# A change to a kernel

A Trainium2 kernel in raw Bass. Each change is traced through the code before it is run; then its result is given, and at the end why.

## The inputs

From the reference program:

~~~python
D_MODEL = 1024
BATCH = 1
SEQ = 512
DEPTH = 2
MEM_LEN = 256
D_FF = 2816
CONV_CH = 256
CONV_W = 31
SC_CH = 256
SC_W = 3
N_HEADS = 8
HEAD_DIM = 64
ATT_W = N_HEADS * HEAD_DIM
IDX_HEADS = 4
IDX_DIM = 64
TOPK_MAX = 256
Q_BLOCK = 128
ROPE_THETA = 10000.0
XA_HEADS = 4
XA_DIM = D_MODEL // XA_HEADS
MIX_W = CONV_CH + SC_CH + ATT_W
SPLIT_SIZES = (CONV_CH, CONV_CH,
               SC_CH, SC_CH, SC_CH,
               ATT_W, ATT_W, ATT_W,
               IDX_HEADS * IDX_DIM, IDX_DIM, IDX_HEADS)
N_IN = sum(SPLIT_SIZES)
SPLIT_POINTS = tuple(int(v) for v in np.cumsum(SPLIT_SIZES)[:-1])
IDX_SCALE = (IDX_HEADS ** -0.5) * (IDX_DIM ** -0.5)
RET_HEADS = 4
RET_QK_DIM = 64
RET_V_DIM = 128
RET_CHUNK = 128
DIFF_HEADS = 4
DIFF_HEAD_DIM = 64
DIFF_V_DIM = 2 * DIFF_HEAD_DIM
FFN_HIDDEN = ((int(math.ceil(8 * D_MODEL / 3)) + 255) // 256) * 256
NORM_EPS = 1e-6
RET_Q_W = RET_HEADS * RET_QK_DIM
RET_V_W = RET_HEADS * RET_V_DIM
DIFF_V_W = DIFF_HEADS * DIFF_V_DIM
def setup_inputs(seed=0):
    out = dict(first_inputs(seed))
    for name, value in second_inputs(seed + 1).items():
        if name != "x":
            out[name + "_2"] = value
    return out
def setup_inputs(seed=0):
    import zlib
    import numpy as np
    out = dict(_drawn_inputs(seed))
    spreads = {}
    factors = {'ffn1_norm': 3.291,
     'conf_ln_g': 4.903,
     'conf_ln_b': 4.841,
     'xa_norm': 8.0,
     'mem_norm': 8.0,
     'ffn2_norm': 5.337,
     'final_norm': 3.314,
     'ret_norm_2': 17.005,
     'diff_norm_2': 12.894,
     'ffn_norm_2': 2.979,
     'final_norm_2': 8.119}
    for name, (base, spread) in spreads.items():
        noise = np.random.default_rng([zlib.crc32(name.encode()), seed]).standard_normal(out[name].shape)
        drawn = base * np.exp(spread * noise) if base else spread * noise
        out[name] = __import__('jax').numpy.asarray(drawn.astype(out[name].dtype))
    for name, factor in factors.items():
        out[name] = (out[name] * factor).astype(out[name].dtype)
    return out
~~~

## The kernel

This version passes the check below. Parts that the changes do not touch are left out, as marked.

~~~python
import math
from contextlib import ExitStack, contextmanager
import numpy as np
import concourse.bass as bass
from concourse import mybir
F32 = mybir.dt.float32
F32R = mybir.dt.float32r
I32 = mybir.dt.int32
ACT = mybir.ActivationFunctionType
ALU = mybir.AluOpType
AX_X = mybir.AxisListType.X
P = 128
S = 512
D = 1024
F = 2816
KT = D // P
NQ = S // P
MEM = 256
RING = 4
CH = KT * P
BIG = 1e30
TAKEN = -3e38
EPS = 1e-6
LN_EPS = 1e-5
TAPS, SC_TAPS = 31, 3
TOPK = 128
ROUNDS = TOPK // 8
PAD, SC_PAD = TAPS - 1, SC_TAPS - 1
MADE, ADDED = 2 * TAPS, 2 * TAPS - 2
LOG_GAMMA = [math.log(1.0 - 2.0 ** (-5 - h)) for h in range(4)]
SLOPE = [2.0 ** (-8.0 * (h + 1) / 4) for h in range(4)]
LAM_INIT = [0.8 - 0.6 * math.exp(-0.3 * m) for m in range(2)]
TWO_PI = (6.28125, 0.0019350051879882812, 2 * math.pi - 6.28125 - 0.0019350051879882812)
ROUND = 1.5 * 2 ** 23
C_ID, C_ONE, C_ROT, C_DIST, C_NEG, C_DEC, C_BIG, C_INV = 0, 128, 256, 384, 896, 1408, 1920, 2048
C_N = C_INV + 1
G_FFN1, G_FINAL, G_MIX, G_XA, G_MEM, G_FFN2, G_ATTN2, G_FINAL2, G_FFNN2 = 0, 16, 24, 40, 56, 72, 88, 104, 112
G_DW, G_DWB = 128, 252
G_JOINT = 280
G_LNG, G_LNB, G_SC, G_RET, G_DIF = 256, 260, 264, 276, 278
G_N = 3 * P
# ... lines 42 to 45 left out
C_AV, C_AG, C_BG, C_CG, C_BH, C_Q, C_K, C_V = 3, 5, 7, 9, 11, 13, 17, 21
IN2 = [12, 16, 20, 21, 13, 17, 22, 23, 14, 18, 0, 2, 15, 19, 4, 5, 1, 3, 6, 7, 8, 9, 10, 11]
D_Q, D_K, D_V = [0, 4, 8, 12], [1, 5, 9, 13], [2, 6]
R_Q, R_K, R_V, R_G = [10, 16], [11, 17], [14, 18], 20
VALUES2 = [c + e for c in D_V + R_V for e in range(2)]
ITEM0 = 4
R_SLOTS = [12, 13, 14, 15, 18, 19, 20, 21]
R_HEADS = {16: (0, 1), 22: (2, 3)}
R_BACK = {20: (0, 1)}
F_GROUPS = [(0, 8), (8, 8), (16, 6)]
F_TILES = F // P
N_FFN = 2 * F_TILES + KT * len(F_GROUPS)
O_MIX = N_FFN
O_OUT = O_MIX + len(IN1)
O_WQ = O_OUT + 8
O_KV = O_WQ + 8
O_WO = O_KV + 16
# ... lines 63 to 68 left out
FREE = -1
L2_AT = [2 * N_L1, 2 * N_L1 + N_L2]
assert all((n + c) % RING < 3 for n in L2_AT for c in D_V + R_V)
LAG = 3
ROPES, SCORES1, TRANS1, PV1, PVMM1 = 11, 32, 48, 12, 8
TAP_STEPS = range(7, 24)
def taps_at(c):
    n = len(TAP_STEPS)
    return range((c - TAP_STEPS[0]) * MADE // n, (c - TAP_STEPS[0] + 1) * MADE // n) if c in TAP_STEPS else range(0)
ROUNDS_AT = [0] * 3 + [2, 2, 1, 3, 3, 4, 3, 3, 3] + [2] * 9 + [2, 1, 1]
LATE_ROUNDS = [0, 1, 1]
assert sum(ROUNDS_AT) + sum(LATE_ROUNDS) == 3 * ROUNDS
def rounds_before(p):
    return sum(ROUNDS_AT[:p])
WTILES = [0, 128, 384, 768]
def constants():
    c = np.zeros((P, C_N), np.float32)
    p = np.arange(P)[:, None]
    m = np.arange(S)[None, :]
    c[:, C_ID:C_ID + P] = np.eye(P)
    for j in range(P):
        c[j + 32 if j % 64 < 32 else j - 32, C_ROT + j] = -1.0 if j % 64 < 32 else 1.0
    dist = 384 + p - m
    c[:, C_DIST:C_DIST + S] = dist
    c[:, C_NEG:C_NEG + S] = np.where(dist >= 0, 0.0, -BIG)
    c[:, C_DEC:C_DEC + S] = np.where(m - p >= 0, m - p, 1e9)
    c[:, C_BIG:C_BIG + P] = np.where(np.arange(P)[None, :] <= p, 0.0, BIG)
    inv = (10000.0 ** (-np.arange(0, 64, 2) / 64)).astype(np.float32)
    c[:, C_INV] = inv[np.arange(P) % 32]
    c[:, C_ONE:C_ONE + P] = 1.0
    return c
class At:
    def __init__(self, base, i=0):
        self.base, self.i = base, i
        self.slot, self.no, self.turn = base % RING, base + 4 * i, base // RING + i
    def plus(self, c):
        return At(self.base + c, self.i)
def swapped(n, c):
    return c if (n - c % 2) % RING < 3 else c ^ 1
class Chain:
    def __init__(self, sem):
        self.sem, self.base, self.k = sem, 0, 0
    def done(self, eng, ins):
        ins.then_inc(self.sem, 1)
        self.k += 1
        eng.wait_ge(self.sem, self.base + self.k)
    @contextmanager
    def loop(self, eng, start, end, per):
        base, k = self.base, self.k
        with eng.Fori(start, end) as i:
            self.base = base + (i - start) * per
            yield i
            assert self.k == k + per, f"per should be {self.k - k}"
        self.base, self.k = base, k + per * (end - start)
def two_blocks(nc, A, out):
    ctx = ExitStack()
    with ctx:
        def sb(name, shape, dt=F32):
            return ctx.enter_context(nc.sbuf_tensor(name, shape, dt))
        def sem(name):
            return ctx.enter_context(nc.semaphore(name))
# ... lines 130 to 138 left out
        with ExitStack() as operands:
            u_hi, u_lo, h_hi, h_lo = (
                operands.enter_context(nc.sbuf_tensor(n, [P, KT * S], F32R)) for n in ("u_hi", "u_lo", "h_hi", "h_lo"))
        spare = sb("spare", [P, 4 * KT * S])
        U_HI, U_LO, H_HI = 0, KT, 2 * KT
        bank = [ctx.enter_context(nc.psum_tensor(f"bank{i}", [P, S], F32)) for i in range(8)]
        def from_slot(n):
            return [bank[(n + i) % RING] for i in range(RING)] + bank[RING:]
        def two_slots(w, p, k):
            slots = slice(p.slot, p.slot + 2) if p.slot < 3 else slice(0, RING, 3)
            return w[:, slots, k * P:(k + 1) * P]
        def block_at(p, t, banks=None):
            o = banks[t // 2] if banks else bank[(p.slot + t // 2) % RING]
            return o[:, t % 2 * 2 * P:t % 2 * 2 * P + 2 * P]
        def view(at, n):
            return mem[:, at:at + n]
        def tile(t, k, n=1):
            if isinstance(k, int):
                return t[:, k * S:(k + n) * S]
            return t[:, bass.ds(k * S, n * S)]
        def col(k):
            return par[:, k:k + 1] if isinstance(k, int) else par[:, bass.ds(k, 1)]
        def f32(ap):
            return ap.bitcast(F32)
# ... lines 163 to 165 left out
        y_buf = [view(13572, S), view(14084, S)]
        square, diag = y_buf
        rope_t = view(14596, S)
        sumsq = rope_t
        conv = [view(15108, S), view(15620, S)]
        gate_t, tanh_t, up_t = view(0, S), view(S, S), view(2 * S, S)
        pair_s = [[tile(spare, U_HI + 2 * b + i) for i in range(2)] for b in range(4)]
        px = [tile(spare, U_HI + 4 + i)[:, 0:MEM] for i in range(4)]
        q_t, k_t, v_t = view(0, 2048), view(2048, 2048), view(4096, 2048)
        work = [view(6144 + WTILES[t], P * (t + 1)) for t in range(NQ)]
        pt = [[view(7424 + 1664 * i, 2048) for i in range(2)],
              [spare[:, U_LO * S + 1664 * i:U_LO * S + 1664 * i + 2048] for i in range(2)]]
        q_idx = [view(7424 + S * h, S) for h in range(2)]
        a_pad = [view(9472 + (PAD + S) * i, PAD + S) for i in range(2)]
        k_idx = view(10556, S)
        tap_t = [tile(spare, H_HI + 6 + i) for i in (0, 1, KT, KT + 1)]
        rot_c, rot_s, rstd_2 = (tile(spare, H_HI + i) for i in (4, 5, KT + 4))
        relu_t = [view(8448 + S * i, S) for i in range(2)]
        c_pad = [view(11520 + (SC_PAD + S) * i, SC_PAD + S) for i in range(2)]
        b_gate = [view(12548 + S * i, S) for i in range(2)]
        yb_t = [view(10752, S), b_gate[0]]
        qx = view(0, 4096)
        km, vm = view(4096, 2048), view(6144, 2048)
        mem_in = view(8192, 2048)
        ptx = [view(10240 + 1024 * i, 1024) for i in range(2)]
        dq_t, dk_t, dv_t = view(0, 1024), view(1024, 1024), view(2048, 2048)
# ... lines 192 to 213 left out
        var, inv = small[:, 24:28], small[:, 28:32]
# ... lines 215 to 224 left out
        D_BANK = ((4, 5), (0, 1))
        V_BANK = (7, 4)
        R_BANK = (6, 5)
        I_BANK = (4, 5, 6, 7)
        S_BANK, T_BANK = (4, 5, 3), (6, 7)
# ... lines 230 to 234 left out
        rounded = sem("rounded")
        split = sem("split")
        tiles = sem("tiles")
        taken = sem("taken")
        u_rounded, u_ready = sem("u_rounded"), sem("u_ready")
        sq_sum = sem("sq_sum")
        stat_mm, stat_var, stat_inv, stat_diag, stat_bc, rstd_set = (
            sem(n) for n in ("stat_mm", "stat_var", "stat_inv", "stat_diag", "stat_bc", "rstd_set"))
        x_set, x_tr = sem("x_set"), sem("x_tr")
        par_tr, par_set, tab_set, pool_set = sem("par_tr"), sem("par_set"), sem("tab_set"), sem("pool_set")
        tab_sin = sem("tab_sin")
        f_tanh, f_prod, f_rounded, f_ready = sem("f_tanh"), sem("f_prod"), sem("f_rounded"), sem("f_ready")
        rot_mm, roped = sem("rot_mm"), sem("roped")
        k_low = sem("k_low")
        wi_tr, wi_set = sem("wi_tr"), sem("wi_set")
        idx_mm, idx_relu, idx_add = sem("idx_mm"), sem("idx_relu"), sem("idx_add")
        pads, a_tanh, a_glu = sem("pads"), sem("a_tanh"), sem("a_glu")
        tap_made, tap_added = sem("tap_made"), sem("tap_added")
        y_made, y_rounded, y_ready = sem("y_made"), sem("y_rounded"), sem("y_ready")
        v_mm, v_set = sem("v_mm"), sem("v_set")
        ln_mean, ln_cent, ln_sq, ln_mm, ln_v, ln_i, ln_d, ln_bc, ln_y, ln_z, ln_t = (
            sem(n) for n in ("ln_mean", "ln_cent", "ln_sq", "ln_mm", "ln_v", "ln_i", "ln_d", "ln_bc", "ln_y", "ln_z", "ln_t"))
        masked = sem("masked")
        s_mm, s_min, p_exp, p_norm, t_mm, t_set, pv_mm = (
            sem(n) for n in ("s_mm", "s_min", "p_exp", "p_norm", "t_mm", "t_set", "pv_mm"))
# ... lines 260 to 269 left out
        W = {n: A[n].rearrange("l (k p) n -> l p k n", p=P) for n in (
# ... lines 271 to 274 left out
        def _(sp_e):
            def load(p, w, l, k0, kn, c, width=P):
                sp_e.wait_ge(split, p.no + 1)
                dst = raw[:, p.slot, 0:kn * P].rearrange("p (k n) -> p k n", n=P)[:, :, 0:width]
                cols = slice(c, c + width) if isinstance(c, int) else bass.ds(c, width)
                sp_e.dma_start(dst, w[l, :, k0:k0 + kn, cols]).then_inc(raw_in[p.slot], 16)
            def load_ffn(n, l, gate, up, down, ahead=0):
                for f0, fn in F_GROUPS:
                    with sp_e.Fori(0 if f0 else ahead, fn // 2) as i:
                        for j in range(4):
                            load(At(n + j, i), W[up if j % 2 else gate], l, 0, KT, (i * 2 + (f0 + j // 2)) * P)
                    n = n + 2 * fn
                    with sp_e.Fori(0, 2) as i:
                        for j in range(4):
                            load(At(n + j, i), W[down], l, f0, fn, (i * 4 + j) * P)
                    n = n + 8
            def load_plain(n, l, name, chunks, first=0, values=False):
                with sp_e.Fori(0, chunks // 4) as i:
                    for j in range(4):
                        load(At(n + j, i), W[name], l, 0, KT, (i * 4 + (first + (swapped(n + j, j) if values else j))) * P)
# ... lines 295 to 319 left out
            for l in range(2):
                n = L1_AT[l]
                load_ffn(n, l, "ffn1_w_gate", "ffn1_w_up", "ffn1_w_down", ahead=1 - l)
                for c in range(N_IN1):
                    first, width = IN1[c if c < C_V else C_V + swapped(n + O_MIX + c, c - C_V)]
                    load(At(n + O_MIX + c), W["w_in"], l, 0, KT, first, width)
                    if c == 9:
                        sp_e.wait_ge(roped, ROPES * l + 1)
                        sp_e.dma_start(k_idx[64:P, :], k_idx[0:64, :]).then_inc(k_low, 16)
                load_plain(n + O_OUT, l, "w_out", 8)
# ... lines 330 to 348 left out
        def _(pe):
            mm = nc.tensor.matmul
            def chunk(p, rhs_hi, rhs_lo, kn=KT, last=None, n=S, ks=None, order=None, to=None, after=None):
                order = order or range(kn)
                ks = ks or order
# ... lines 354 to 371 left out
            def stat(q):
                pe.wait_ge(sq_sum, 8 * q)
                for t in range(NQ):
                    ins = mm(bank[7][:, t:t + 1], sumsq[:, t * P:(t + 1) * P], one, start=True, stop=True)
                if q == 8:
                    for t in range(NQ):
                        ins = mm(bank[7][:, NQ + t:NQ + t + 1], j_sum[:, t * P:(t + 1) * P], one, start=True, stop=True)
                ins.then_inc(stat_mm, 1)
            def spread(q):
                pe.wait_ge(stat_diag, q + 1)
                mm(bank[7][:, :], ones, diag, start=True, stop=True).then_inc(stat_bc, 1)
            def first_two(p, q, j, **kw):
                last = (u_ready, 8 * q + 8)
                if j == 0:
                    pe.wait_ge(u_ready, 8 * q + 6)
                chunk(p, u_hi, u_lo, last=last if j == 0 else None)
                if j == 0 and q and q != 8:
                    stat(q)
                if j == 1 and q and q != 8:
                    spread(q)
            def result_transpose(k):
                pe.wait_ge(z_rounded, k + 1)
                if k >= 2:
                    pe.wait_ge(x_set, 16 + k - 1)
                for t in range(NQ):
                    ins = nc.tensor.transpose(bank[4 + k % 2][:, t * P:(t + 1) * P], z_in[:, k * S + t * P:k * S + (t + 1) * P], ident)
                ins.then_inc(x_tr, 1)
# ... lines 399 to 432 left out
            def plain(at, chunks, hi, lo, n=S, last=None):
                if last is not None:
                    pe.wait_ge(last[0], last[1] - 2)
                    for j in range(4):
                        chunk(At(at + j), hi, lo, n=n, last=last if j == 0 else None)
                with pe.Fori(0 if last is None else 1, chunks // 4) as i:
                    for j in range(4):
                        chunk(At(at + j, i), hi, lo, n=n)
            def rotate(r0, r, n, src, rows=P):
                pe.wait_ge(taken, n + RING + 1)
                if r >= 2:
                    pe.wait_ge(roped, r0 + r - 1)
                mm(bank[R_BANK[r % 2]][0:rows, :], rot[0:rows, 0:rows], src[0:rows, :], start=True, stop=True).then_inc(rot_mm, 1)
            def transposes(e, src, blocks, to, width=P):
                for j in range(blocks):
                    ins = nc.tensor.transpose(bank[to][:, j * P:(j + 1) * P], src[:, j * P:(j + 1) * P], ident)
                ins.then_inc(e, 1)
            def values(p, hi, lo, blocks, outs, last, n=S, after=None):
# ... lines 451 to 456 left out
                for t, o in zip(blocks, outs):
# ... lines 458 to 464 left out
                    elif t == 1:
                        ins.then_inc(v_mm, 1)
            def values_half(n, c, hi, lo, to=None, after=None):
                p, blocks = At(n - c % 2), (2, 3) if c % 2 else (0, 1)
                values(p, hi, lo, blocks, [block_at(p, t, to) for t in blocks], NQ - 1, after=after)
# ... lines 470 to 480 left out
            for l in range(2):
                L = L1_AT[l]
# ... lines 483 to 485 left out
                for c in range(N_IN1):
# ... lines 487 to 489 left out
                        chunk(At(n0 + c), u_hi, u_lo)
                    else:
                        values_half(n0 + c, c - C_V, u_hi, u_lo)
                    p = c - 1
                    if p == 1:
                        rotate(r0, 0, n0, y_buf[0], 64)
                        for t in range(NQ):
                            ins = nc.tensor.transpose(bank[7][:, 4 * t:4 * t + 4], y_buf[0][64:68, t * P:(t + 1) * P],
                                                      const[64:68, C_ID + 64:C_ID + 68])
                        ins.then_inc(wi_tr, 1)
                    if 1 <= p < 3:
                        rotate(r0, p, n0 + p, y_buf[p % 2])
                    if C_Q <= p < C_V:
                        rotate(r0, 3 + p - C_Q, n0 + p, y_buf[p % 2])
                    if p == 3:
                        pe.wait_ge(roped, r0 + 3)
                        pe.wait_ge(k_low, 16 * (l + 1))
                    if 3 <= p < 6:
                        for i in range(4 * p - 12, 4 * p - 8):
                            t, h = 1 + i // 4, i % 4
                            rows = slice(64 * (h % 2), 64 * (h % 2) + 64)
                            if i >= 4:
                                pe.wait_ge(idx_relu, 12 * l + i - 3)
                            mm(bank[I_BANK[i % 4]][:, 0:P * (t + 1)], q_idx[h // 2][rows, t * P:(t + 1) * P],
                               k_idx[rows, 0:P * (t + 1)], start=True, stop=True).then_inc(idx_mm, 1)
                s0, t0 = SCORES1 * l, TRANS1 * l
                pe.wait_ge(roped, r0 + ROPES)
                pe.wait_ge(taken, n0 + N_IN1 + RING)
                pe.wait_ge(v_set, 10 * l + 6)
                def pv_pair(c):
                    pe.wait_ge(t_set, t0 + 8 * c + 8)
                    if c:
                        pe.wait_ge(o_ready, PV1 * l + c)
                    for j in range(NQ):
                        for e in range(2):
                            at = j * S + 64 * (2 * c + e)
                            ins = mm(turned[2][64 * e:64 * e + 64, j * P:S], v_t[:, at:at + 64],
                                     pt[c % 2][e][:, j * S:j * 3 * P + S], start=j == 0, stop=j == NQ - 1)
                    ins.then_inc(pv_mm, 1)
# ... lines 529 to 584 left out
                s0, t0 = SCORES1 * l + 16, TRANS1 * l + 32
                pe.wait_ge(taken, n0 + 8 + RING)
                pe.wait_ge(v_set, 10 * l + 10)
                for i in range(16 + LAG + 2):
# ... lines 589 to 614 left out
            for l in range(2):
                L = L2_AT[l]
# ... lines 617 to 620 left out
                def free_bank(c):
                    if c < 12:
                        return None
                    if c in (R_V[0] + 2, R_V[1] + 2):
                        pe.wait_ge(v_set, v0 + 8 + 3 * R_V.index(c - 2))
                        return FREE
                    return L + (c - 4 if c < 14 else c - 2)
                def blocks_of(c):
                    pe.wait_ge(taken, L + c + RING + 1)
                def d_scores(i):
                    h, t = divmod(i, NQ)
                    if t == 0:
                        blocks_of(D_K[h])
                    if i:
                        pe.wait_ge(s_min, s0 + i)
                    at = h % 2 * S
                    for j in range(2):
                        rows = slice(64 * j, 64 * j + 64)
                        ins = mm(bank[4 + j][:, 0:P * (t + 1)], dq_t[rows, at + t * P:at + (t + 1) * P],
                                 dk_t[rows, at:at + P * (t + 1)], start=True, stop=True)
                    ins.then_inc(s_mm, 1)
                def d_transposes(i):
                    pe.wait_ge(p_norm, s0 + i + 1)
                    if i:
                        pe.wait_ge(t_set, t0 + i)
                    if i == 0:
                        blocks_of(4)
                    if i >= 6 and i % 4 == 2:
                        pe.wait_ge(o_ready, o0 + (i - 6) // 4 + 1)
                    transposes(t_mm, d_s[i % 4][0], i % 4 + 1, 6)
# ... lines 651 to 664 left out
                def d_back(h):
                    pe.wait_ge(d_scaled, 4 * l + h + 1)
                    pe.wait_ge(t_set, t0 + min(4 * h + 6, 16))
                    transposes(d_tr, d_z, NQ, 6)
# ... lines 669 to 681 left out
                def r_values(h):
                    e, x_ = divmod(h, 2)
                    pe.wait_ge(r_dec, 8 * l + 4 * e + 4)
                    blocks_of(R_V[e] + 1)
                    pe.wait_ge(v_set, v0 + 6 + 3 * (e + 1))
                    for t in range(NQ):
                        for j in range(t + 1):
                            ins = mm(r_bank[x_][:, t * P:(t + 1) * P], sd[x_][j][:, (t - j) * P:(t - j + 1) * P],
                                     rv_t[:, j * S + h * P:j * S + (h + 1) * P], start=j == 0, stop=j == t)
                    ins.then_inc(rpv_mm, 1)
                def r_back(h):
                    pe.wait_ge(r_scaled, 4 * l + h + 1)
                    pe.wait_ge(s_min, s0 + 16)
                    if h >= 2:
                        pe.wait_ge(r_out, 4 * l + h - 1)
                    transposes(r_tr, r_z[h % 2], NQ, 4 + h % 2)
# ... lines 698 to 733 left out
                def some(c, ks):
                    chunk(At(n0 + c), h_hi, h_lo, ks=ks, order=order)
# ... lines 736 to 759 left out
        def _(act):
            a = nc.scalar.activation
            chain = Chain(chain_a)
            def round_weights(p, ahead=RING):
                act.wait_ge(raw_in[p.slot], (p.turn + (1 + ahead // 4)) * 16)
                if ahead:
                    act.wait_ge(tiles, p.no + 1)
                a(w_hi[:, p.slot, :], raw[:, p.slot, :], ACT.Copy).then_inc(rounded, 1)
            def finish(q, k, gain):
                a(tile(u_hi, k), tile(x, k), ACT.Copy, scale=col(gain)).then_inc(u_rounded, 1)
            def keep_rstd(q):
                act.wait_ge(stat_bc, q + 1)
                a(rstd[:, :], bank[7][:, :], ACT.Copy).then_inc(rstd_set, 1)
            def step(p, more=True):
                if more:
                    round_weights(p)
            def ffn(n, q, f, gain, more=True, joint=False):
                for g, (f0, fn) in enumerate(F_GROUPS):
                    def pair(p, f_at, h_at):
                        step(p)
                        act.wait_ge(taken, p.no + RING + 1)
                        a(tanh_t, gate_t, ACT.Tanh, scale=0.5).then_inc(f_tanh, 1)
                        step(p.plus(1))
                        act.wait_ge(f_prod, F_TILES * f + f_at + 1)
                        a(tile(h_hi, h_at), gate_t, ACT.Copy).then_inc(f_rounded, 1)
# ... lines 785 to 799 left out
                    def down(p, k, more):
                        step(p, more)
                        if end:
                            act.wait_ge(taken, p.no + RING + 1)
                            finish(q + 1, k, gain + k)
                        if end and joint:
                            a(tile(j_sq, k), tile(x, k), ACT.Square, scale=col(G_FINAL + k)).then_inc(j_squared, 1)
# ... lines 807 to 816 left out
            def plain_finish(n, q, gain):
                with act.Fori(0, 2) as i:
                    for j in range(4):
                        step(At(n + j, i))
                        act.wait_ge(taken, At(n + j, i).no + RING + 1)
                        finish(q, i * 4 + j, i * 4 + (gain + j))
            def values_stored(v0, n, c, dst, scales, to=None, more=True):
                p = At(n - c % 2)
                if c % 2:
                    act.wait_ge(tiles, p.no + 2)
                else:
                    act.wait_ge(v_mm, v0 + c // 2 + 1)
                for t in (2,) if c % 2 else (0, 1):
                    at = t * S + c // 2 * 2 * P
                    a(dst[:, at:at + 2 * P], block_at(p, t, to), ACT.Copy, scale=scales[:, t:t + 1]).then_inc(v_set, 1)
                if c % 2 and more:
                    step(p)
                    step(p.plus(1))
# ... lines 835 to 854 left out
            for l in range(2):
                L = L1_AT[l]
# ... lines 857 to 859 left out
                for c in range(N_IN1):
                    if c < C_V:
                        step(At(n0 + c))
                    if c == 1:
                        keep_rstd(q)
                    p = c - 1
                    if 3 <= p < 6:
                        for i in range(4 * p - 12, 4 * p - 8):
                            act.wait_ge(idx_mm, 12 * l + i + 1)
                            if i >= 2:
                                act.wait_ge(idx_add, 12 * l + i - 1)
                            n = P * (i // 4 + 2)
                            a(relu_t[i % 2][:, 0:n], bank[I_BANK[i % 4]][:, 0:n], ACT.Relu).then_inc(idx_relu, 1)
                    if c in (C_AG, C_AG + 1):
                        act.wait_ge(taken, n0 + c + RING + 1)
                        a(y_buf[c % 2], y_buf[c % 2], ACT.Tanh, scale=0.5).then_inc(a_tanh, 1)
                    for n in taps_at(c):
                        i, j = n % 2, n // 2
                        if n < 2:
                            act.wait_ge(a_glu, 4 * l + i + 1)
                        if n >= 6:
                            act.wait_ge(tap_added, ADDED * l + n - 5)
                        w, src = col(G_DW + 2 * (TAPS * l + j) + i), a_pad[i][:, j:j + S]
                        if j == 0:
                            ins = a(conv[i], src, ACT.Identity, scale=w, bias=col(G_DWB + 2 * l + i))
                        else:
# ... lines 886 to 890 left out
                for i in range(16 + LAG + 3):
# ... lines 892 to 915 left out
                    if i in (10, 11):
# ... lines 917 to 920 left out
                        act.wait_ge(ln_z, 2 * l + c + 1)
                        a(y_buf[c], conv[c], ACT.Tanh, scale=0.5).then_inc(ln_t, 1)
                    if i in (12, 13):
                        c = i - 12
# ... lines 925 to 975 left out
            for l in range(2):
                L = L2_AT[l]
# ... lines 978 to 981 left out
                def decays(e):
                    if e:
                        act.wait_ge(r_dec, 8 * l + 4)
                    for x_ in range(2):
                        a(decay_t[x_], const[:, C_DEC:C_DEC + S], ACT.Exp, scale=LOG_GAMMA[2 * e + x_]).then_inc(dec_set, 1)
                def squares(src, junk, sums, e):
                    for t in range(NQ):
                        ins = a(junk[:, t * P:(t + 1) * P], src[:, t * P:(t + 1) * P], ACT.Square, accum_out=sums[:, t:t + 1])
                    ins.then_inc(e, 1)
                def scale_tokens(dst, src, by, e):
                    for t in range(NQ):
                        ins = a(dst[:, t * P:(t + 1) * P], src[:, t * P:(t + 1) * P], ACT.Copy, scale=by[:, t:t + 1])
                    ins.then_inc(e, 1)
                def d_copy(i):
                    act.wait_ge(t_mm, t0 + i + 1)
                    if i >= 4:
                        act.wait_ge(pv_mm, pv0 + i - 3)
                    a(d_pt[i % 4], bank[6][:, 0:P * (i % 4 + 1)], ACT.Copy).then_inc(t_set, 1)
                def d_exp(i):
                    act.wait_ge(s_min, s0 + i + 1)
                    for j in range(2):
                        p_ = d_s[i % 4][j]
                        ins = a(p_, p_, ACT.Exp, bias=neg_max[2 * (i % 4) + j], scale=-1.0, accum_out=row_sum[2 * (i % 4) + j])
                    ins.then_inc(p_exp, 1)
                def r_scale(h):
                    act.wait_ge(r_inv_set, 2 * l + h // 2 + 1)
                    scale_tokens(r_z[h % 2], turned[2 + h % 2], r_var[:, 4 * h:4 * h + 4], r_scaled)
                def r_copy(h):
                    act.wait_ge(r_tr, 4 * l + h + 1)
                    a(z_t[h], bank[4 + h % 2][:, :], ACT.Copy, scale=col(G_RET + l)).then_inc(r_out, 1)
                def r_round(h):
                    act.wait_ge(r_gated, 4 * l + h + 1)
                    a(tile(h_hi, h), z_t[h], ACT.Copy).then_inc(r_rounded, 1)
# ... lines 1015 to 1073 left out
            for t in range(2):
                yt = y_out[:, t * D:(t + 1) * D]
                a(yt, yt, ACT.Copy, scale=inv[:, t:t + 1]).then_inc(y_scaled[t], 1)
        @block.vector
        def _(v):
            tt, ts, stt = nc.vector.tensor_tensor, nc.vector.tensor_scalar, nc.vector.scalar_tensor_tensor
            chain = Chain(chain_v)
            def rest_of_weights(p, ahead=RING):
                v.wait_ge(rounded, p.no + ahead + 1)
                tt(w_lo[:, p.slot, :], raw[:, p.slot, :], f32(w_hi[:, p.slot, :]), ALU.subtract).then_inc(split, 1)
            def rest(dst_hi, dst_lo, src, scale, e):
                stt(dst_lo, src, scale, f32(dst_hi), ALU.mult, ALU.subtract).then_inc(e, 1)
            def scaled(dst, p, factor=1.0, src=None):
                v.wait_ge(tiles, p.no + 1)
                stt(dst, (src or bank[p.slot])[:, :], factor, rstd[:, :], ALU.mult, ALU.mult).then_inc(taken, 1)
            def values_taken(v0, n, c, dst, scales, to=None, more=True):
                p, at = At(n - 1), 3 * S + c // 2 * 2 * P
                v.wait_ge(tiles, p.no + 2)
                v.wait_ge(v_set, v0 + c // 2 * 3 + 3)
                ts(dst[:, at:at + 2 * P], block_at(p, 3, to), scales[:, 3:4], None, ALU.mult).then_inc(taken, 2)
                if more:
                    rest_of_weights(p)
                    rest_of_weights(p.plus(1))
            def make_diag(values, to, e):
                for t in range(NQ):
                    ins = ts(to[:, t * P:(t + 1) * P], ident, values[:, t:t + 1], None, ALU.mult)
                ins.then_inc(e, 1)
# ... lines 1101 to 1115 left out
            def finish(q, k, gain):
                v.wait_ge(u_rounded, k + 8 * q + 1)
                rest(tile(u_hi, k), tile(u_lo, k), tile(x, k), col(gain), u_ready)
            def residual(p, k, factor):
                v.wait_ge(tiles, p.no + 1)
                stt(tile(x, k), bank[p.slot][:, :], factor, tile(x, k), ALU.mult, ALU.add).then_inc(taken, 1)
            def result(k):
                v.wait_ge(x_tr, 8 + k + 1)
                nc.vector.tensor_copy(y_out.rearrange("p (t d) -> p t d", t=NQ)[:, :, k * P:(k + 1) * P],
                                      bank[4 + k % 2][:, :].rearrange("p (t n) -> p t n", n=P)).then_inc(x_set, 1)
            def ffn(n, q, f, gain, factor, more=True):
                for g, (f0, fn) in enumerate(F_GROUPS):
                    def gate(p, f_at):
                        if f_at is not None:
                            v.wait_ge(f_ready, F_TILES * f + (f_at - 1) + 1)
                        v.wait_ge(tiles, p.no + 1)
                        tt(gate_t, bank[p.slot][:, :], rstd[:, :], ALU.mult).then_inc(taken, 1)
                    def up(p, f_at, h_at):
                        v.wait_ge(tiles, p.no + 1)
                        tt(up_t, bank[p.slot][:, :], rstd[:, :], ALU.mult).then_inc(taken, 1)
                        v.wait_ge(f_tanh, F_TILES * f + f_at + 1)
                        chain.done(v, stt(gate_t, tanh_t, 1.0, gate_t, ALU.add, ALU.mult))
                        tt(gate_t, gate_t, up_t, ALU.mult).then_inc(f_prod, 1)
                        rest_of_weights(p)
                        v.wait_ge(f_rounded, F_TILES * f + f_at + 1)
                        rest(tile(h_hi, h_at), tile(h_lo, h_at), gate_t, 1.0, f_ready)
# ... lines 1142 to 1175 left out
            def plain_finish(n, q, gain):
                with v.Fori(0, 2) as i:
                    for j in range(4):
                        residual(At(n + j, i), i * 4 + j, 1.0)
                        rest_of_weights(At(n + j, i))
                        finish(q, i * 4 + j, i * 4 + (gain + j))
            def normalise(i, p, s_at):
                v.wait_ge(p_exp, s_at + 1)
                chain.done(v, nc.vector.reciprocal(row_inv[i % 4], row_sum[i % 4]))
                ts(p, p, row_inv[i % 4], None, ALU.mult).then_inc(p_norm, 1)
# ... lines 1186 to 1194 left out
            v.wait_ge(x_squared, NQ)
            ts(var, var, 1.0 / D, EPS, ALU.mult, ALU.add).then_inc(stat_var, 1)
            v.wait_ge(stat_inv, 1)
            make_diag(inv, diag, stat_diag)
# ... lines 1199 to 1204 left out
            chain.done(v, stt(ang, turns, -TWO_PI[1], ang, ALU.mult, ALU.add))
            stt(cos_t[:, :], turns, -TWO_PI[2], ang, ALU.mult, ALU.add).then_inc(tab_set, 1)
            v.wait_ge(tab_sin, 1)
            chain.done(v, stt(cos_t[:, :], sin_t[:, :], -2.0, sin_t[:, :], ALU.mult, ALU.mult))
            chain.done(v, ts(cos_t[:, :], cos_t[:, :], 1.0, None, ALU.add))
            stt(sin_t[:, :], sin_t[:, :], 2.0, cos_half, ALU.mult, ALU.mult).then_inc(tab_set, 1)
            for i in range(2):
                pr = lam_in[:, 2 * i * P:(2 * i + 1) * P]
# ... lines 1213 to 1229 left out
            for l in range(2):
                L = L1_AT[l]
                turned = from_slot(L + O_OUT)
                ffn(L, 4 * l, 2 * l, G_MIX + 8 * l, 0.25)
                n0, q, r0 = L + O_MIX, 4 * l + 1, ROPES * l
                def rotary(p, dst, factor=1.0, rows=P):
                    at = At(n0 + p)
                    v.wait_ge(tiles, at.no + 1)
                    tt(y_buf[p % 2][0:rows, :], bank[at.slot][0:rows, :], rot_s[0:rows, :], ALU.mult)
                    if rows < P:
                        tt(y_buf[0][64:68, :], bank[at.slot][64:68, :], rstd[64:68, :], ALU.mult)
                    stt(dst[0:rows, :], bank[at.slot][0:rows, :], factor, rot_c[0:rows, :], ALU.mult, ALU.mult).then_inc(taken, 1)
                def combine(r, p, dst, factor=1.0, rows=P):
                    v.wait_ge(rot_mm, r0 + r + 1)
                    v.wait_ge(taken, n0 + p + RING + 1)
                    stt(dst[0:rows, :], bank[R_BANK[r % 2]][0:rows, :], factor, dst[0:rows, :], ALU.mult, ALU.add).then_inc(roped, 1)
                def top_rounds(first, last):
                    for n in range(first, min(last, 3 * ROUNDS)):
                        w = work[1 + n // ROUNDS]
                        chain.done(v, nc.vector.max(max8, w))
                        chain.done(v, nc.vector.match_replace(w, max8, w, TAKEN))
                def take(c):
                    at = At(n0 + c)
                    if c == 0:
                        rotary(0, k_idx, rows=64)
                    elif c < C_AV:
                        rotary(c, q_idx[c - 1])
                    elif c < C_AG:
                        if c == C_AV:
                            v.wait_ge(pads, l + 1)
                        scaled(a_pad[c - C_AV][:, PAD:], at)
                    elif c < C_BG:
                        scaled(y_buf[c % 2], at)
                    elif c < C_CG:
                        scaled(b_gate[c - C_BG], at)
                    elif c < C_BH:
                        if c == C_CG:
                            for i in range(2):
                                chain.done(v, nc.vector.memset(c_pad[i][:, 0:SC_PAD], 0.0))
                        v.wait_ge(tiles, at.no + 1)
                        tt(c_pad[c - C_CG][:, SC_PAD:], bank[at.slot][:, :], rstd_2, ALU.mult).then_inc(taken, 1)
                    elif c < C_Q:
                        v.wait_ge(tiles, at.no + 1)
                        v.wait_ge(taken, n0 + C_CG + c - C_BH + RING + 1)
                        cp = c_pad[c - C_BH][:, SC_PAD:]
                        tt(cp, bank[at.slot][:, :], cp, ALU.mult).then_inc(taken, 1)
                    elif c < C_K:
                        rotary(c, tile(q_t, c - C_Q), -0.125)
                    elif c < C_V:
                        rotary(c, tile(k_t, c - C_K))
                def rounds():
                    top_rounds(rounds_before(p), rounds_before(p + 1))
                for c in range(N_IN1):
                    if c == 0:
                        rest_of_weights(At(n0))
                        norm_scale(q)
                        continue
                    if c == 1:
                        v.wait_ge(rstd_set, q + 1)
                        tt(rot_s, rstd[:, :], sin_t[:, :], ALU.mult)
                        tt(rstd_2, rstd[:, :], rstd[:, :], ALU.mult)
                        chain.done(v, tt(rot_c, rstd[:, :], cos_t[:, :], ALU.mult))
                        take(0)
                    if c == 2:
                        combine(0, 0, k_idx, rows=64)
                        v.wait_ge(wi_tr, l + 1)
                        ts(w_idx, bank[7][:, 0:16], 1.0 / 16, None, ALU.mult).then_inc(wi_set, 1)
                    if c < C_V:
                        take(c)
                        rest_of_weights(At(n0 + c))
                    elif (c - C_V) % 2:
                        values_taken(10 * l, n0 + c, c - C_V, v_t, inv)
                    p = c - 1
                    if 1 <= p < 3:
                        combine(p, p, q_idx[p - 1])
                    if p == 3:
                        v.wait_ge(wi_set, l + 1)
                    if 3 <= p < 6:
                        for i in range(4 * p - 12, 4 * p - 8):
                            t, h = 1 + i // 4, i % 4
                            v.wait_ge(idx_relu, 12 * l + i + 1)
                            if h:
                                v.wait_ge(idx_add, 12 * l + i)
                            n = P * (t + 1)
                            base = work[t] if h else const[:, C_NEG + S - n:C_NEG + S]
                            stt(work[t], relu_t[i % 2][:, 0:n], w_idx[:, 4 * t + h:4 * t + h + 1], base, ALU.mult, ALU.add)\
                                .then_inc(idx_add, 1)
                        v.wait_ge(idx_add, 12 * l + 4 * p - 8)
                    if p in (C_AG, C_AG + 1):
                        i = p - C_AG
                        v.wait_ge(a_tanh, 2 * l + i + 1)
                        ap = a_pad[i][:, PAD:]
                        stt(ap, y_buf[p % 2], 1.0, ap, ALU.add, ALU.mult).then_inc(a_glu, 1)
                        v.wait_ge(a_glu, 4 * l + i + 1)
                    if C_Q <= p < C_K:
                        combine(3 + p - C_Q, p, tile(q_t, p - C_Q), -0.125)
                    if C_K <= p < C_V:
                        combine(3 + p - C_Q, p, tile(k_t, p - C_K))
                    if p >= 3:
                        rounds()
                def mask_of(t):
                    ts(work[t], work[t], TAKEN / 2, BIG, ALU.is_gt, ALU.mult).then_inc(masked, 1)
                mask_of(1)
                mask_of(2)
                s0, t0 = SCORES1 * l, TRANS1 * l
                for i in range(16 + LAG + 4):
                    if i < 16:
                        t, b = i % 4, i % 4
                        n = P * (t + 1)
                        v.wait_ge(s_mm, s0 + i + 1)
# ... lines 1340 to 1366 left out
                    if i in (1, 2):
                        c = i - 1
                        if c == 0:
                            v.wait_ge(taken, n0 + C_Q + RING)
                        g = G_SC + 2 * SC_TAPS * l + c
                        chain.done(v, ts(yb_t[c], c_pad[c][:, 0:S], col(g), None, ALU.mult))
# ... lines 1373 to 1381 left out
                    if i == 5:
                        v.wait_ge(ln_mean, l + 1)
                        for c in range(2):
                            stt(conv[c], turned[3][:, :], -1.0 / 256, conv[c], ALU.mult, ALU.add).then_inc(ln_cent, 1)
                    if i == 7:
                        v.wait_ge(ln_mm, l + 1)
                        ts(ln_var, turned[3][:, 0:NQ], 1.0 / 256, LN_EPS, ALU.mult, ALU.add).then_inc(ln_v, 1)
                    if i == 8:
                        v.wait_ge(ln_i, l + 1)
# ... lines 1391 to 1395 left out
                    if i in (12, 13):
                        c = i - 12
                        v.wait_ge(ln_t, 2 * l + c + 1)
                        stt(conv[c], y_buf[c], 1.0, conv[c], ALU.add, ALU.mult).then_inc(a_glu, 1)
                    if i in (14, 15):
                        c = i - 14
# ... lines 1402 to 1456 left out
            for l in range(2):
                L = L2_AT[l]
# ... lines 1459 to 1463 left out
                def take2(c):
                    at, src = At(L + c), bank[6] if c == 4 else turned[c % 4] if c < 12 else x_bank[c % 2]
                    if c in D_Q:
                        scaled(tile(dq_t, D_Q.index(c) % 2), at, -0.125, src)
                    elif c in D_K:
                        scaled(tile(dk_t, D_K.index(c) % 2), at, 1.0, src)
                    elif c in R_Q:
                        scaled(tile(rq_t, R_Q.index(c)), at, 1.0, src)
                    elif c in R_K:
                        scaled(tile(rk_t, R_K.index(c)), at, 0.125, src)
                    else:
                        scaled(gate_s[c - R_G], at, 1.0, src)
# ... lines 1476 to 1488 left out
                def d_normalise(i):
                    b = i % 4
                    p0, p1 = d_s[b]
                    r0_, r1_ = row_inv[2 * b], row_inv[2 * b + 1]
                    v.wait_ge(p_exp, s0 + i + 1)
                    chain.done(v, nc.vector.reciprocal(small[:, 16 + 2 * b:18 + 2 * b], small[:, 8 + 2 * b:10 + 2 * b]))
                    chain.done(v, ts(r1_, r1_, neg_lam[:, l:l + 1], None, ALU.mult))
                    chain.done(v, ts(p1, p1, r1_, None, ALU.mult))
                    stt(p0, p0, r0_, p1, ALU.mult, ALU.add).then_inc(p_norm, 1)
                def r_decay(r):
                    e, j = divmod(r, NQ)
                    if j == 0:
                        v.wait_ge(dec_set, 4 * l + 2 * e + 2)
                        if e:
                            v.wait_ge(rpv_mm, 4 * l + 2)
                    v.wait_ge(r_mm, 8 * l + r + 1)
                    for x_ in range(2):
                        ins = tt(sd[x_][j], r_bank[x_][:, 0:S - j * P], decay_t[x_][:, 0:S - j * P], ALU.mult)
                    ins.then_inc(r_dec, 1)
                def variance(sums, e):
                    ts(sums, sums, 1.0 / P, EPS, ALU.mult, ALU.add).then_inc(e, 1)
                def gate(h):
                    v.wait_ge(g_tanh, 4 * l + h + 1)
                    chain.done(v, stt(gate_s[h], tanh_g[h % 2], 1.0, gate_s[h], ALU.add, ALU.mult))
                def gated(h):
                    v.wait_ge(r_out, 4 * l + h + 1)
                    stt(z_t[h], z_t[h], 0.5, gate_s[h], ALU.mult, ALU.mult).then_inc(r_gated, 1)
                def r_rest(h):
                    v.wait_ge(r_rounded, 4 * l + h + 1)
                    rest(tile(h_hi, h), tile(h_lo, h), z_t[h], 1.0, r_ready)
                for c in range(24):
# ... lines 1520 to 1543 left out
                    if l == 0 and 4 <= c < 12:
                        k = c - 4
                        if k == 0:
                            v.wait_ge(j_set, 1)
                        stt(tile(x, k), tile(x, k), col(G_FINAL + k), j_scale, ALU.mult, ALU.mult).then_inc(x_set, 1)
                    if c - 1 >= R_G:
                        gate(c - 1 - R_G)
# ... lines 1551 to 1576 left out
            v.wait_ge(stat_mm, 12)
            ts(var, bank[7][:, 0:NQ], 1.0 / D, EPS, ALU.mult, ALU.add).then_inc(stat_var, 1)
            v.wait_ge(stat_inv, 13)
            v.wait_ge(x_set, 24)
            for t in range(2, NQ):
                yt = y_out[:, t * D:(t + 1) * D]
                ts(yt, yt, inv[:, t:t + 1], None, ALU.mult).then_inc(y_scaled[t], 1)
        @block.gpsimd
        def _(pool):
            tt, ts = nc.gpsimd.tensor_tensor, nc.gpsimd.tensor_scalar
            chain = Chain(chain_p)
            def add_square(k):
                chain.done(pool, tt(square, tile(x, k), tile(x, k), ALU.mult))
                tt(sumsq, sumsq, square, ALU.add).then_inc(sq_sum, 1)
            def clear_sum():
                chain.done(pool, nc.gpsimd.memset(sumsq, 0.0))
# ... lines 1593 to 1607 left out
            def norm_inv(q):
                pool.wait_ge(stat_var, q + 1)
                if q == 8:
                    chain.done(pool, tt(j_inv, j_var, minus_half[:, 0:NQ], ALU.pow))
                tt(inv, var, minus_half[:, 0:NQ], ALU.pow).then_inc(stat_inv, 1)
            nc.gpsimd.memset(par_in[:, 2 * P:3 * P], 0.0).then_inc(pool_set, 1)
            nc.gpsimd.memset(minus_half, -0.5).then_inc(pool_set, 1)
# ... lines 1615 to 1617 left out
            for l in range(2):
                L = L1_AT[l]
# ... lines 1620 to 1648 left out
            for l in range(2):
                L = L2_AT[l]
# ... lines 1651 to 1653 left out
                def power(var_, c, ready, count, e):
                    pool.wait_ge(ready, count)
                    tt(var_[:, c], var_[:, c], minus_half[:, c], ALU.pow).then_inc(e, 1)
# ... lines 1657 to 1666 left out
INPUTS = [
# ... lines 1668 to 1673 left out
def kernel(**inputs):
    import concourse.bacc as bacc
    from concourse.bass_utils import run_bass_kernel_spmd as run
    nc = bacc.Bacc("TRN2", target_bir_lowering=False, num_devices=1)
    arrays = {f"in_{name}": np.ascontiguousarray(inputs[name]) for name in INPUTS}
    arrays["in_consts"] = constants()
    aps = {name[3:]: nc.dram_tensor(name, a.shape, mybir.dt.from_np(a.dtype), kind="ExternalInput").ap()
           for name, a in arrays.items()}
    out = nc.dram_tensor("out", (1, S, D), F32, kind="ExternalOutput").ap()
    two_blocks(nc, aps, out)
    r = run(nc, [arrays], core_ids=[0])
    return r.results[0]["out"]
~~~

## The check

Each version is built for the chip and then run in the instruction-level simulator with its race detector on. The run must end, and the outputs must be finite and agree with the reference within bounds. A version can fail by a data race, a semaphore race, a deadlock, NaN or inf, wrong values, a read of memory that it has not written, or a refusal by the build. The simulator fills memory that was never written with NaN and refuses most reads of bytes that still belong to an earlier tile. The race detector takes semaphore waits and drains, with what follows from them, as order. Queue order serves between TensorE's matmuls and transposes, except in the row-tile case below; on another engine it does not order a compute instruction's write after an earlier compute instruction's read, whatever the distance. It also counts as data races, when nothing orders them, two engines on one PSUM bank and 32-partition quadrant, reads included; two matmuls from different row tiles of one tiling mode into one bank and quadrant; and two Pool instructions in which different Q7 cores both read or both write the same 16 partitions, the cores being counted from each operand's start partition. A wait on an engine's compute instruction covers its earlier compute instructions. Most reads of SBUF or PSUM bytes last written under another tensor's name are refused, padding included.

## Change 1, to the kernel above

~~~diff
--- before.py
+++ after.py
@@ -87,14 +87,14 @@
     m = np.arange(S)[None, :]
     c[:, C_ID:C_ID + P] = np.eye(P)
     for j in range(P):
-        c[j + 32 if j % 64 < 32 else j - 32, C_ROT + j] = -1.0 if j % 64 < 32 else 1.0
+        c[j + 32 if j % 64 < 32 else j - 32, C_ROT + j] = 1.0
     dist = 384 + p - m
     c[:, C_DIST:C_DIST + S] = dist
     c[:, C_NEG:C_NEG + S] = np.where(dist >= 0, 0.0, -BIG)
     c[:, C_DEC:C_DEC + S] = np.where(m - p >= 0, m - p, 1e9)
     c[:, C_BIG:C_BIG + P] = np.where(np.arange(P)[None, :] <= p, 0.0, BIG)
     inv = (10000.0 ** (-np.arange(0, 64, 2) / 64)).astype(np.float32)
-    c[:, C_INV] = inv[np.arange(P) % 32]
+    c[:, C_INV] = inv[np.arange(P) % 32] * np.where(np.arange(P) % 64 < 32, 1.0, -1.0)
     c[:, C_ONE:C_ONE + P] = 1.0
     return c
 class At:
@@ -176,6 +176,7 @@
         pt = [[view(7424 + 1664 * i, 2048) for i in range(2)],
               [spare[:, U_LO * S + 1664 * i:U_LO * S + 1664 * i + 2048] for i in range(2)]]
         q_idx = [view(7424 + S * h, S) for h in range(2)]
+        halves = q_idx
         a_pad = [view(9472 + (PAD + S) * i, PAD + S) for i in range(2)]
         k_idx = view(10556, S)
         tap_t = [tile(spare, H_HI + 6 + i) for i in (0, 1, KT, KT + 1)]
@@ -244,7 +245,7 @@
         par_tr, par_set, tab_set, pool_set = sem("par_tr"), sem("par_set"), sem("tab_set"), sem("pool_set")
         tab_sin = sem("tab_sin")
         f_tanh, f_prod, f_rounded, f_ready = sem("f_tanh"), sem("f_prod"), sem("f_rounded"), sem("f_ready")
-        rot_mm, roped = sem("rot_mm"), sem("roped")
+        rot_mm, roped, changed = sem("rot_mm"), sem("roped"), [sem(f"changed{i}") for i in range(2)]
         k_low = sem("k_low")
         wi_tr, wi_set = sem("wi_tr"), sem("wi_set")
         idx_mm, idx_relu, idx_add = sem("idx_mm"), sem("idx_relu"), sem("idx_add")
@@ -499,8 +500,6 @@
                         ins.then_inc(wi_tr, 1)
                     if 1 <= p < 3:
                         rotate(r0, p, n0 + p, y_buf[p % 2])
-                    if C_Q <= p < C_V:
-                        rotate(r0, 3 + p - C_Q, n0 + p, y_buf[p % 2])
                     if p == 3:
                         pe.wait_ge(roped, r0 + 3)
                         pe.wait_ge(k_low, 16 * (l + 1))
@@ -870,6 +869,15 @@
                                 act.wait_ge(idx_add, 12 * l + i - 1)
                             n = P * (i // 4 + 2)
                             a(relu_t[i % 2][:, 0:n], bank[I_BANK[i % 4]][:, 0:n], ACT.Relu).then_inc(idx_relu, 1)
+                    if C_Q <= p < C_V:
+                        act.wait_ge(taken, n0 + p + RING + 1)
+                        if p == C_Q:
+                            act.wait_ge(idx_relu, 12 * (l + 1))
+                        if p >= C_Q + 2:
+                            act.wait_ge(roped, r0 + 3 + p - C_Q - 1)
+                        for h in range(4):
+                            at, to = 32 * h, 32 * (h ^ 1)
+                            act.dma_start(halves[p % 2][to:to + 32, :], y_buf[p % 2][at:at + 32, :]).then_inc(changed[p % 2], 16)
                     if c in (C_AG, C_AG + 1):
                         act.wait_ge(taken, n0 + c + RING + 1)
                         a(y_buf[c % 2], y_buf[c % 2], ACT.Tanh, scale=0.5).then_inc(a_tanh, 1)
@@ -1240,9 +1248,12 @@
                         tt(y_buf[0][64:68, :], bank[at.slot][64:68, :], rstd[64:68, :], ALU.mult)
                     stt(dst[0:rows, :], bank[at.slot][0:rows, :], factor, rot_c[0:rows, :], ALU.mult, ALU.mult).then_inc(taken, 1)
                 def combine(r, p, dst, factor=1.0, rows=P):
-                    v.wait_ge(rot_mm, r0 + r + 1)
+                    v.wait_ge(rot_mm, 3 * l + r + 1)
                     v.wait_ge(taken, n0 + p + RING + 1)
                     stt(dst[0:rows, :], bank[R_BANK[r % 2]][0:rows, :], factor, dst[0:rows, :], ALU.mult, ALU.add).then_inc(roped, 1)
+                def combine_halves(p, dst, factor):
+                    v.wait_ge(changed[p % 2], 64 * (4 * l + (p - C_Q) // 2 + 1))
+                    stt(dst, halves[p % 2], factor, dst, ALU.mult, ALU.add).then_inc(roped, 1)
                 def top_rounds(first, last):
                     for n in range(first, min(last, 3 * ROUNDS)):
                         w = work[1 + n // ROUNDS]
@@ -1294,6 +1305,10 @@
                         combine(0, 0, k_idx, rows=64)
                         v.wait_ge(wi_tr, l + 1)
                         ts(w_idx, bank[7][:, 0:16], 1.0 / 16, None, ALU.mult).then_inc(wi_set, 1)
+                    if C_Q <= c - 2 < C_K:
+                        combine_halves(c - 2, tile(q_t, c - 2 - C_Q), -0.125)
+                    if C_K <= c - 2 < C_V:
+                        combine_halves(c - 2, tile(k_t, c - 2 - C_K), 1.0)
                     if c < C_V:
                         take(c)
                         rest_of_weights(At(n0 + c))
@@ -1321,10 +1336,6 @@
                         ap = a_pad[i][:, PAD:]
                         stt(ap, y_buf[p % 2], 1.0, ap, ALU.add, ALU.mult).then_inc(a_glu, 1)
                         v.wait_ge(a_glu, 4 * l + i + 1)
-                    if C_Q <= p < C_K:
-                        combine(3 + p - C_Q, p, tile(q_t, p - C_Q), -0.125)
-                    if C_K <= p < C_V:
-                        combine(3 + p - C_Q, p, tile(k_t, p - C_K))
                     if p >= 3:
                         rounds()
                 def mask_of(t):
~~~

### Trace

1. Hunks in order.
   - `constants`: the C_ROT entries all become 1.0. Column C_INV gets a minus sign on partitions with p % 64 >= 32.
   - `halves = q_idx`: new name for mem columns 7424..7936 and 7936..8448.
   - Semaphores: `changed[0]` and `changed[1]` are added.
   - PE: the rotates for C_Q..C_V-1 (p = 13..20) are removed, with their waits on `taken` and `roped`.
   - ACT: four DMAs per p from `y_buf[p % 2]` to `halves[p % 2]`.
   - Vector: the `rot_mm` count base changes from 11l to 3l, and `combine_halves` is added.
   - Vector: `combine_halves(c - 2)` runs before `take(c)`, and the old combine calls at p are removed.

2. Signs. The old product gives out[j] = -y[j+32] in a first half and +y[j-32] in a second half, with y = x·rstd·sin. With the signed C_INV the angle is negated on second halves, so sin changes sign there and cos does not. The new out[j] for j < 32 is y[j+32] = -x[j+32]·|rstd sin|-style product, equal to the old one. For j = 40 it is y[8], with the plus sign kept. The printed table lines are `cos_t = sin_t*-2*sin_t + 1` and `sin_t = sin_t*2*cos_half`: the first is even in the angle, and the second is odd when cos_half is even. Part of the reduction is left out. It subtracts `turns` times TWO_PI, and the only change is a sign of the input. The 64-row rotate for k_idx uses the same matrix corner, and partitions 0..31 and 32..63 follow the same rule.

3. Counts of `rot_mm`. PE still runs rotate 0, 1 and 2 per layer, so 3 increments each. `v.wait_ge(rot_mm, 3 * l + r + 1)` asks for 1, 2, 3 in layer 0 and 4, 5, 6 in layer 1. Only `combine` with r < 3 is still called, which matches.

4. Counts of `roped`. Three combines plus p = 13..20 make 11, equal to ROPES. Is every `combine_halves` reached? c - 2 = 13 at c = 15 and c - 2 = 20 at c = 22. The V width of 512 gives chunks 21..24, so c = 22 exists. PE's `roped >= r0 + ROPES` is met, and the waits at r0+1 (SP) and r0+3 (PE) refer to unchanged combines.

5. Counts of `changed`. p = 13 goes to `changed[1]`, four DMAs of 16 make 64, and the wait is 64·(0+0//2+1) = 64. p = 14 goes to `changed[0]`, wait 64. p = 17 waits 64·3 = 192 and p = 20 waits 64·(7//2+1) = 256. Layer 1 at p = 13 waits 64·5 = 320, and 256+64 = 320. Could increments of a later group meet an earlier wait? The DMAs of p+2 follow ACT's wait for `roped` at r0+3+(p+2)-13-1. For p+2 = 15 that is r0+4, which is the combine of p = 13, itself after its wait on 64. So at most four DMAs are open per semaphore, and each wait is for their full sum. The Trainium skill (DMA: Bandwidth & Descriptors) warns that partial counts and shared semaphores mislead; a wait for the full total of all open DMAs is outside that case. Across layers, p = 13 of layer 1 is after vector's last `changed[1]` wait of layer 0 (p = 19), by `taken`.

6. Source of the DMA. Vector's rotary writes `y_buf` with `tt` and then increments `taken` on the following `stt`. ACT waits `taken >= n0 + p + RING + 1`, the same figure the removed rotate used, and a wait covers the earlier `tt`. Who overwrites y_buf while the DMA reads? The next writer is the rotary of p+2 at vector c = p+2, and `combine_halves(p)` stands before `take(c)` there and waits for `changed`. For p = 19 and 20 there is no such rotary. Vector waits at c = 21 and 22, and the printed later writes (ACT's Tanh after `ln_z`) follow vector increments. Each DMA moves 32 partitions, dim 0 only, fp32 on both sides. It is a plain copy on the ACT queue, with no cast.

7. Destination of the DMA. Columns 7424..8448 hold q_idx, read by the index matmuls. ACT's `idx_relu >= 12 * (l + 1)` at p = 13 means all 12 Relus ran, each after its `idx_mm`, so all PE reads are over. p = 14 comes later on the same ACT sequencer, after that wait. Neighbours: work[3] ends at 6912+512 = 7424, relu_t starts at 8448, a_pad at 9472. Only pt[0][0] (7424..9472) also covers it. pt takes transposed probabilities, made after PE's wait for `roped` r0+11, hence after the last read of halves. All these views are one tensor `mem`, so the name matches, and the four blocks 32..63, 0..31, 96..127, 64..95 cover all 128 partitions. No element is read unwritten.

8. Does `combine_halves` lack an order on `dst`? The old combine waited vector's own `taken`, and the new one does not. The rotary's `stt` to q_t increments `taken`, ACT waits for that value, issues the DMA, and vector waits for `changed`. The order follows through ACT, so the read of dst is ordered after its write. Both inputs are SBUF at partition 0, so there is no quadrant mismatch.

9. Waits lost on PE.
   - Ring banks: chunk is partly left out, but its weights depend on `split`. The split of tile c comes from vector's `rest_of_weights` at c - 4, after `take(c - 4)`, so bank reuse of the slot follows. For values at c = 21 and 22 that means takes 17 and 18, the same two slots.
   - Banks 5 and 6: rotates 3..10 no longer write them. The scores on banks 4 and 5 come after `roped` r0+11 and `taken`. The last index Relu reads precede ACT's DMAs and so that `roped` value.

10. Cycle check.
    - Vector c = 15 needs ACT's block at c = 14. That block follows `step(14)` and needs `taken` of 13, from vector c = 13.
    - Vector c = 16 needs ACT c = 15, which needs `taken` of 14.
    - ACT c = 16 (p = 15) needs `taken` of 15 and `roped` r0+4, both from vector c = 15, which has passed its own wait on ACT c = 14.
    - The last case, vector c = 22, needs ACT c = 21, which needs `taken` of 20. `values_taken` comes only after it.
    - Taps: ACT's block at c stands before the taps at c. Vector at c already needed ACT's `step(c)` and so the taps at c - 1, so no new dependency on Pool's tap sums arises.
    - ACT's wait on `idx_relu` is on its own finished work at c = 6.

11. Build limits. Two semaphores are added and no SBUF. The largest semaphore value is 512. SP and ACT are the two HWDGE issuers that the Trainium skill names (DMA: Bandwidth & Descriptors), and each DMA has few descriptors. The full semaphore list is partly left out, and two more is small growth.

12. Values. The factor -0.125 (q) or 1.0 (k) multiplies halves exactly as it multiplied the rotated bank, and the swap is an exact fp32 move, so accuracy does not fall.

13. Weighing. No fault was found. The riskiest new access is the DMA's read of y_buf against the rotary two steps later, closed by `v.wait_ge(changed[p % 2], ...)` ahead of `take(c)`. Next is the write over q_idx, closed by `act.wait_ge(idx_relu, 12 * (l + 1))`. The residual doubt is the unseen table lines. The forecast is a pass.

Verdict before the run: it passes the check (chance of passing: 87 in 100).

### Result

The version passed the check. It also gave the right result on a Trainium2 chip.

## Why change 1 passed

A near version deadlocked:

~~~text
DeadlockException: Deadlock detected!
simulate(): machine quiescent with 10 timeline(s) still parked — deadlock:
  Core 0: DVE waits for PE, PE waits for DVE.
  The program has branches, so an instruction said to be still to come may never run.
  Core 0: DVE is stuck at I-23021 (EventSemaphore, just before kernel.py:1253): rot_mm (Sem147) is 5 and must be >= 12. PE I-7554 (Matmult, kernel.py:446) would add 1, but comes 1 instruction after I-7553, where PE is stuck.
[cut]
~~~

From that version to this one:

~~~diff
--- before.py
+++ after.py
@@ -1249,5 +1249,5 @@
                     stt(dst[0:rows, :], bank[at.slot][0:rows, :], factor, rot_c[0:rows, :], ALU.mult, ALU.mult).then_inc(taken, 1)
                 def combine(r, p, dst, factor=1.0, rows=P):
-                    v.wait_ge(rot_mm, r0 + r + 1)
+                    v.wait_ge(rot_mm, 3 * l + r + 1)
                     v.wait_ge(taken, n0 + p + RING + 1)
                     stt(dst[0:rows, :], bank[R_BANK[r % 2]][0:rows, :], factor, dst[0:rows, :], ALU.mult, ALU.add).then_inc(roped, 1)
~~~

PE loses the eight rotates of `C_Q <= p < C_V`, so `rot_mm` rises by 3 per layer, while `roped` still rises by `ROPES` = 11. One counter's base therefore had to change and the other's had to stay.

`v.wait_ge(rot_mm, 3 * l + r + 1)` gives 4, 5, 6 in layer 1, which PE reaches.

The near version kept `r0 + r + 1`. With r0 = 11, its first combine in layer 1 asks for 12. The message reads "rot_mm (Sem147) is 5 and must be >= 12": 3 from layer 0, plus rotates 0 and 1 of layer 1. Rotate 2 likely holds PE at I-7553. It needs `taken` of chunk 2, which the vector engine gives only after `combine(0, ...)`, and also `roped` >= 12, which that same combine would give. Layer 0 could not show the fault, since r0 = 0 there.

The new exchange is ordered too. `combine_halves(c - 2)` waits for all four DMAs before `take(c)` rewrites the same `y_buf`. ACT's wait for `idx_relu` of 12 per layer precedes the first write over `q_idx`. That only the full DMA increment means the data has landed is stated in the Trainium skill (DMA: Bandwidth & Descriptors). The counting rule comes from the code and the message.

The trace in hindsight. The forecast was right. Step 3 decided it: it recounted `rot_mm` as 4, 5, 6 in layer 1, exactly what the near version lacked. Steps 5, 6 and 7 close the DMA risks.

Step 7 is false in "Only pt[0][0] (7424..9472) also covers it": `vm` spans 6144..8192 and `mem_in` 8192..10240, so both overlap `halves`. Step 11 is false in "The largest semaphore value is 512": that holds for `changed`; `raw_in` waits of 16 per turn pass 800 by the second stack.

Steps 2 (table lines), 9 (`chunk`) and 11 (the semaphore list) leaned on left-out lines; the pass and the correct chip result settle the sign doubt and the build doubt for this version.

To carry over. When a change removes some increments of a semaphore whose waits share a per-layer base with another semaphore, recount each semaphore's increments per layer and test its waits in the second layer, where the base is first nonzero.
